# A change to a kernel

A Trainium2 kernel in raw Bass. Each change is traced through the code before it is run; then its result is given, and at the end why.

## The inputs

From the reference program:

~~~python
D_MODEL = 1024
BATCH = 1
SEQ = 256
DEPTH = 2
N_MIXERS = 2
N_SB_LAYERS = (DEPTH + 1) // 2
N_MLA_LAYERS = DEPTH // 2
Q_BLOCK = 128
EPS = 1e-6
SB_HEADS = 16
SB_HEAD_DIM = D_MODEL // SB_HEADS
MLA_HEADS = 16
MLA_Q_LORA = 256
MLA_KV_LORA = 128
MLA_NOPE_DIM = 64
MLA_ROPE_DIM = 32
MLA_V_DIM = 64
ROPE_THETA = 10000.0
D_FF = 2816
FFN_RESIDUAL_WEIGHT = 0.5
N_NORMS_PER_LAYER = 6
N_A_LAYERS = DEPTH // 2
N_B_LAYERS = DEPTH - N_A_LAYERS
PLE_DIM = 256
NORM_EPS = 1e-6
GATED_NORM_EPS = 1e-5
SSM_EXPAND = 2
D_INNER = SSM_EXPAND * D_MODEL
SSM_HEADDIM = 64
SSM_HEADS = D_INNER // SSM_HEADDIM
SSM_GROUPS = 8
SSM_HPG = SSM_HEADS // SSM_GROUPS
SSM_STATE = 128
CONV_K = 4
CONV_DIM = D_INNER + 2 * SSM_GROUPS * SSM_STATE
D_IN_PROJ = D_INNER + CONV_DIM + SSM_HEADS
SSD_CHUNK = 128
HEAD_DIM = 64
N_Q_HEADS = D_MODEL // HEAD_DIM
N_KV_HEADS = 2
Q_PER_KV = N_Q_HEADS // N_KV_HEADS
WINDOW = 128
ROT_DIM = HEAD_DIM // 4
ROPE_THETA_2 = 500000.0
PEER_HEADS = 8
N_KEYS = 128
def setup_inputs(seed=0):
    out = dict(first_inputs(seed))
    for name, value in second_inputs(seed + 1).items():
        if name != "x":
            out[name + "_2"] = value
    return out
def setup_inputs(seed=0):
    import zlib
    import numpy as np
    out = dict(_drawn_inputs(seed))
    spreads = {}
    factors = {'ssm_conv_b_2': 3.175,
     'ssm_D_2': 2.99,
     'kv_norm_2': 5.363,
     'kv_b_2': 5.688,
     'attn_norm_2': 8.0,
     'q_b_2': 8.0,
     'sinks_2': 8.0,
     'o_b_2': 15.421,
     'ple_norm_2': 6.93}
    for name, (base, spread) in spreads.items():
        noise = np.random.default_rng([zlib.crc32(name.encode()), seed]).standard_normal(out[name].shape)
        drawn = base * np.exp(spread * noise) if base else spread * noise
        out[name] = __import__('jax').numpy.asarray(drawn.astype(out[name].dtype))
    for name, factor in factors.items():
        out[name] = (out[name] * factor).astype(out[name].dtype)
    return out
~~~

## The kernel

This version passes the check below. Parts that the changes do not touch are left out, as marked.

~~~python
import concourse.bass as bass
from concourse import mybir
from contextlib import ExitStack
import numpy as np
F32 = mybir.dt.float32
F32R = mybir.dt.float32r
U32 = mybir.dt.uint32
I32 = mybir.dt.int32
ACT = mybir.ActivationFunctionType
ALU = mybir.AluOpType
AX = mybir.AxisListType
P = 128
D = 1024
T = 256
TB = T // P
KD = D // P
# ... lines 17 to 21 left out
QD = NOPE + ROPE
# ... lines 23 to 37 left out
LAYERS = ["ffn0", "sb", "ffn1", "ffn2", "mla", "ffn3", "ssm", "peer0", "ple0", "swa", "peer1", "ple1"]
PARTS = [("ffn0", 3 * FC), ("sb_qkv", 24), ("sb_out", 8), ("ffn1", 3 * FC), ("ffn2", 3 * FC),
         ("mla_in", 4), ("mla_uq", 3), ("mla_ukv", 2), ("mla_out", 8), ("ffn3", 3 * FC),
# ... lines 41 to 53 left out
FIRST_PART = {"ffn0": "ffn0", "sb": "sb_qkv", "ffn1": "ffn1", "ffn2": "ffn2", "mla": "mla_in", "ffn3": "ffn3",
              "ssm": "ssm_dt", "peer0": "peer0_q", "ple0": "ple0_proj", "kv": "swa_kv", "peer1": "peer1_q",
              "ple1": "ple1_proj"}
SPLIT_PARTS = ["ffn0", "sb_qkv", "ffn1", "ffn2", "mla_in", "ffn3", "ssm_dt", "ssm_z", "ssm_xbc", "peer0_q",
               "ple0_gate", "swa_kv", "swa_q", "peer1_q", "ple1_gate",
               "sb_out", "mla_uq", "mla_ukv", "mla_out", "ssm_out", "swa_out", "ple0_proj", "ple1_proj"]
POOL_BLOCKS = {"sb": [24 + 8], "mla": [4 + 3, 2 + 8], "ssm": [], "peer0": [SUBS],
               "ple0": [8 + 2], "kv": [10 + 8], "peer1": [SUBS], "ple1": [8 + 2],
               "ffn0": [2], "ffn1": [2], "ffn2": [2], "ffn3": [2]}
# ... lines 63 to 84 left out
OWN_OF = {"sb": ("neg_strict", 4 * P), "mla": ("neg_causal", 3 * P), "swa": ("neg_window", 3 * P + 256),
          "ssm": ("neg_after", P + 3 * SH), "ple0": ("pT0", 2 * T), "ple1": ("pT1", 2 * T),
# ... lines 87 to 109 left out
SPARE = {AT[f"peer{l}_q"] + SLOTS + i: (l, i) for l in range(2) for i in range(RING)}
SPARE_HELD = RING * BLK // EXPERT
SPARE_PICK = HELD - SPARE_HELD
HELD_BACK = {AT[f"ple{l}_gate"] + 4: PICKS * (l + 1) - 3 for l in range(2)}
EARLY_GATE = {(PH + 7, 1): 0, (PH + 7, 2): 1, (PH + 7, 4): 2, (PH + 7, 5): 3}
# ... lines 115 to 120 stand in the diff
    n_blocks = AT["end"]
    ctx = ExitStack()
    with ctx:
        def sb(name, shape, dt=F32):
            return ctx.enter_context(nc.sbuf_tensor(name, shape, dt))
# ... lines 126 to 141 left out
        rs = sb("rs", [P, 16])
# ... lines 143 to 146 left out
        ps = ctx.enter_context(nc.psum_tensor("ps", [P, 8, 512], F32))
# ... lines 148 to 163 left out
        def rounded(name, at, *dims):
# ... lines 165 to 171 left out
            return in_arena[name, at][(slice(None),) * (1 + len(dims))], at + n
        def gain(v, k):
            o = CAT["gains"][0] + v * KD + k
            return cols[:, o:o + 1]
# ... lines 176 to 182 left out
        x_ready = sem("x_ready")
        x_first = sem("x_first_tile")
# ... lines 185 to 187 left out
        xT_ready = sem("xT_ready")
        hT_a, hT_d = sem("hT_by_act"), sem("hT_by_dve")
# ... lines 190 to 193 left out
        xn, _ = region(0, TB, D)
        ang, _ = region(SPACE - 8 * D, 4, TB, 24)
        ARENA = TB * D
        S = {}
        def of(name):
            if name not in S:
                S[name] = sem(name)
            return S[name]
# ... lines 202 to 247 left out
        def ple_xT(k, b):
            return ps[:, 4 + 2 * b + k // 4, (k % 4) * P:(k % 4 + 1) * P]
# ... lines 250 to 270 left out
        def make_hi(act, b, i=None, per_turn=0):
# ... lines 272 to 274 left out
            act.activation(ring_hi[:, b % SLOTS, :], raw(b), ACT.Copy).then_inc(hi_ready, 1)
# ... lines 276 to 283 left out
        hT_by = {0: 0}
        for v_, name in enumerate(["ffn0", "sb", "ffn1", "ffn2", "mla", "ffn3", "ssm", "peer0", "ple0", "kv", "swa",
                                   "peer1", "ple1"]):
            hT_by[v_ + 1] = hT_by[v_] + KD
        def bank(k, n=1):
# ... lines 289 to 296 left out
        HALF = D // 2
        PIECES = ((0, slice(0, D)), (1, slice(0, HALF)), (1, slice(HALF, D)))
        def entering(n):
            return (LAYERS[n] if LAYERS[n] != "swa" else "kv") if n < len(LAYERS) else None
        LAST_PART = {"sb": "sb_out", "mla": "mla_out", "ssm": "ssm_out", "swa": "swa_out", "ple0": "ple0_gate", "ple1": "ple1_gate"}
        def wait_y(e, n, piece):
            if piece < 2:
                e.wait_ge(y_ready, 2 * n + piece + 1)
            elif LAYERS[n].startswith("peer"):
                e.wait_ge(of("expert_free"), PICKS * (int(LAYERS[n][-1]) + 1))
            else:
                part = LAST_PART.get(LAYERS[n], LAYERS[n])
# ... lines 309 to 315 stand in the diff
        def norm_row():
            return xn[:, 0, HALF:HALF + T]
        def late(n):
            return entering(n + 1) not in (None, "ssm")
        def wait_x(e, n, piece):
            if n < 0:
                e.wait_ge(x_loaded, 16)
            elif piece == 0:
                e.wait_ge(x_first, n + 1)
            else:
                e.wait_ge(x_ready, 2 * n + piece)
# ... lines 327 to 339 left out
        def own_before(name):
            return sum(n in OWN_OF for n in LAYERS[:LAYERS.index(name)])
# ... lines 342 to 389 left out
        def _(pe):
            ident = col("ident")
            pe.wait_ge(cols_loaded, 16)
            def turned(out, b, k):
                return pe.transpose(out, x[:, b, k * P:(k + 1) * P], ident)
            def normed_and_turned(out, b, k):
                return pe.matmul(out, x[:, b, k * P:(k + 1) * P], inverse_rms(b), start=True, stop=True)
            def first_transposes_of_x(name):
                if name == "ssm":
                    pe.wait_ge(xn_first, 1)
# ... lines 400 to 415 stand in the diff
                    last = turned(in_xT(k)[:, 0:P], 0, k)
                    if k % 2:
                        last.then_inc(of("peer_xT0"), 1)
            def unread_products(n, bank_at=7):
                for _ in range(n):
                    pe.matmul(ps[:, bank_at, 3 * P:4 * P], ident, col("ones"), start=True, stop=True)
            def transposes_of_x(name):
                if name == "ssm":
                    unread_products(7)
                first_transposes_of_x(name)
                if name != "ffn0":
                    unread_products(8 if name in ("ssm", "kv") else 2)
                second_transposes_of_x(name)
            def inverse_rows(name, bank_at):
                pe.wait_ge(of("norm_diag"), NORM_ROWS.index(name) + 1)
                for b in range(TB):
# ... lines 432 to 438 stand in the diff
                pe.matmul(dst, a[0], b[0], start=start, stop=False)
                pe.matmul(dst, a[0], b[1], start=False, stop=False)
                return pe.matmul(dst, a[1], b[0], start=False, stop=stop)
            def split_column_block(b, dst, i=None, per_turn=0, entering=None):
                wait_split(pe, b, i, per_turn)
                for k in range(KD):
                    if entering is not None:
                        wait_hT(entering, k)
                    c = slice(k * P, (k + 1) * P)
# ... lines 448 to 450 left out
            def h_tiles(k, b):
                t = slice(b * P, (b + 1) * P)
# ... lines 453 to 455 left out
            def by_rows(dst, tile, b, half, start, stop):
                return products(dst, tile, ring_parts(b, slice(half * 512, half * 512 + 512)), start, stop)
# ... lines 458 to 493 left out
            def w_tiles(k, b):
                t = slice(b * P, (b + 1) * P)
# ... lines 496 to 502 left out
            def ffn(f, name):
                v = NORM_OF[name]
# ... lines 505 to 531 left out
            def stick_breaking():
# ... lines 533 to 542 left out
                def scores(j):
# ... lines 544 to 549 left out
                    for e in range(2):
                        z, h = ps[:, 2 * (j % 2) + e, :], slice(64 * e, 64 * e + 64)
# ... lines 552 to 563 left out
                def values(j):
# ... lines 565 to 567 left out
                    for e in range(2):
                        o, a_ = ps[64 * e:64 * e + 64, 7, :], R["a"][:, e]
                        c = slice((2 * j + e) * 64, (2 * j + e) * 64 + 64)
# ... lines 571 to 585 left out
                split_row_blocks(base, KD, entering=NORM_OF["sb"])
# ... lines 587 to 602 left out
            def mla():
                transposes_of_x("mla")
                R = attention_regions(0)
                base = AT["mla_in"]
                def latent_block(m, tb):
# ... lines 608 to 610 left out
                    for k in (2 * m, 2 * m + 1):
                        if tb == 0:
                            wait_hT(NORM_OF["mla"], k)
                        last = products(ps[:, tb, 0:MLA_IN], h_tiles(k, tb),
                                        ring_parts(b, slice((k % 2) * MLA_IN, (k % 2 + 1) * MLA_IN)),
# ... lines 616 to 632 left out
                for tb in range(TB):
                    pe.wait_ge(of("mla_cTs"), tb + 1)
                    pe.wait_ge(of("mla_cTl"), tb + 1)
                    for n in range(3):
# ... lines 637 to 643 left out
                        for k in range(2):
                            last = products(ps[:, 4 * tb + n, :], c_tiles(k, tb),
                                            ring_parts(b, slice(k * 512, (k + 1) * 512)), k == 0, k == 1)
# ... lines 647 to 667 left out
            def swa():
# ... lines 669 to 671 left out
                for k in range(KD):
# ... lines 673 to 675 left out
                    wait_hT(NORM_OF["kv"], k)
# ... lines 677 to 781 left out
            def ssm():
# ... lines 783 to 786 left out
                for k in range(KD):
                    wait_hT(NORM_OF["ssm"], k)
# ... lines 789 to 801 left out
                def sums(n):
                    into = ps[:, decay_in(n), :]
# ... lines 804 to 891 left out
                def y_tiles(k, b):
                    t = slice(b * P, (b + 1) * P)
# ... lines 894 to 925 left out
            def peer(l):
                R = peer_regions()
                v = NORM_OF[f"peer{l}"]
                base, n0 = AT[f"peer{l}_q"], SUBS * l
                subkeys = split(own_columns(f"peer{l}"), 2, KEYS)
                def block_products(m, k, t):
                    c = slice(k * P, (k + 1) * P)
                    return products(query_in(m)[:, t], (ring_hi[:, (base + m) % SLOTS, c], ring_lo[:, (base + m) % SLOTS, c]),
                                    (hT_hi[:, k, t], hT_lo[:, k, t]), k == 0, k == KD - 1)
                def query_first(m, between=None):
                    wait_split(pe, base + m)
                    for k in range(KD):
# ... lines 938 to 941 left out
                        last = block_products(m, k, slice(0, P))
                    last.then_inc(of("peer_qp0"), 1)
                def key_scores_first(m):
                    pe.wait_ge(of("peer_q0"), 2 * l + m + 1)
                    if m == 0:
                        pe.wait_ge(own_loaded, 16 * (own_before(f"peer{l}") + 1))
                        pe.wait_ge(x_ready, 2 * LAYERS.index(f"peer{l}"))
                    pe.matmul(ps[:, 2 + m, 0:P], R["qT"][:, m, 0:P], subkeys[:, m, :], start=True, stop=True)\
                      .then_inc(of("peer_sp0"), 1)
                def query_second(m):
                    for k in range(KD):
                        if m == 0:
                            wait_hT(v, k)
                        last = block_products(m, k, slice(P, T))
# ... lines 956 to 973 left out
                def values(n, group):
                    tb = n // PH
                    pe.wait_ge(of("peer_diag"), group_count(l, n, group) + 1)
                    for k in range(*groups_of(n)[group]):
# ... lines 978 to 980 left out
                        lower = pe.matmul(ps[:, 2 * tb, :], diag, v[:, 0:HALF], start=first, stop=end)
                        if tb == 1 and (first or end):
                            lower.then_inc(y_ready, 1)
                        pe.matmul(ps[:, 2 * tb + 1, :], diag, v[:, HALF:D], start=first, stop=end)\
# ... lines 985 to 1011 left out
            def ple_beside_values(l, n, group):
                v, pT, first = NORM_OF[f"ple{l}"], ple_regions()[0], AT[f"ple{l}_proj"]
# ... lines 1014 to 1026 left out
                if (n, group) == (PH + 6, 2):
                    pe.wait_ge(of("ple_second_kept"), l + 1)
                    wait_x(pe, BEFORE[f"ple{l}"], 0)
                    for k in range(KD):
                        last = turned(ple_xT(k, 0), 0, k)
# ... lines 1032 to 1036 left out
                    wait_split(pe, AT[f"ple{l}_gate"] + k)
                    for half in range(2):
                        gate_product(l, k, 0, half)
            def ple(l):
                v, first = NORM_OF[f"ple{l}"], AT[f"ple{l}_gate"]
# ... lines 1042 to 1050 stand in the diff
                        last = gate_product(l, k, 1, half)
                    last.then_inc(used, 1)
                pe.wait_ge(hT_d, hT_by[v + 1])
                for b, halves in ((0, (0, 1)), (1, (0,)), (1, (1,))):
                    for k in range(TAIL, KD):
# ... lines 1056 to 1064 left out
            for name in LAYERS:
# ... lines 1066 to 1070 left out
                elif name in ("mla", "swa", "ssm"):
                    {"mla": mla, "swa": swa, "ssm": ssm}[name]()
# ... lines 1073 to 1077 left out
        def _(act):
# ... lines 1079 to 1084 left out
            def squares(parts, into=arena):
                at = 0
                for n, (src, w) in enumerate(parts):
                    junk = into[:, at:at + w]
# ... lines 1089 to 1092 left out
            def square(src, into, stat, done=None, weight=1.0):
                last = act.activation(into, src, ACT.Square, scale=1.0 / (32.0 * weight), accum_out=ss[:, stat:stat + 1])
# ... lines 1095 to 1097 left out
            def squares_of_x(n, piece):
# ... lines 1099 to 1101 left out
                elif piece == 0:
                    act.wait_ge(x_first, n + 1)
                else:
                    act.wait_ge(x_ready, 2 * n + piece)
                square(x[:, b, c], xn[:, b, c], piece, None if piece == 1 else ss_ready)
# ... lines 1107 to 1114 left out
            def squares_of_block(n, b, done=None):
                wait_x(act, n, 2 * b)
                square(x[:, b, :], xn[:, b, :], b, done)
            def statistics(n, weight=None):
# ... lines 1119 to 1124 left out
                if late(n):
# ... lines 1126 to 1134 left out
                act.activation(inverse_rms(0), col("ident"), ACT.Copy, scale=rs[:, 0:1]).then_inc(xn_first, 1)
# ... lines 1136 to 1139 left out
            def first_high_parts(n):
                name = LAYERS[n + 1]
                v, l = NORM_OF[name], int(name[-1])
                own, w = OWN_OF[name]
                act.dma_start(own_columns(name), cols_in[:, CAT[own][0]:CAT[own][0] + w]).then_inc(own_loaded, 16)
                for k in range(KD):
# ... lines 1146 to 1149 left out
                    act.activation(hT_hi[:, k, 0:P], in_xT(k)[:, 0:P], ACT.Copy, scale=gain(v, k))\
                       .then_inc(of("peer_hT0_a"), 1)
                ahead_of(n + 1, 1)
            def inverse_diagonals():
                act.wait_ge(rs_ready, made[0])
                for b in range(TB):
                    last = act.activation(inverse_rms(b), col("ident"), ACT.Copy, scale=rs[:, b:b + 1])
                last.then_inc(of("norm_diag"), 1)
            def norm_in(name):
                v = NORM_OF[name]
                if name in OWN_OF and name != "swa" and not name.startswith("ple") or name == "kv":
                    own, w = OWN_OF["swa" if name == "kv" else name]
                    act.dma_start(own_columns("swa" if name == "kv" else name),
# ... lines 1163 to 1173 stand in the diff
                        squares_of_block(-1, 0)
                    if name != "ssm":
                        squares_of_block(BEFORE[name], 1, ss_ready)
                    make_hi(act, AT[FIRST_PART[name]] + 3)
            def ffn(f, name):
# ... lines 1179 to 1206 left out
                statistics(LAYERS.index(name), 0.5)
            def stick_breaking():
# ... lines 1209 to 1223 left out
                act.activation(R["v"][:, 0, :], bank(0, 2), ACT.Copy, scale=rs[:, 0:1]).then_inc(of("sb_v_a"), 1)
                ahead(KD + 3)
                for j in range(pairs):
# ... lines 1227 to 1230 left out
                    link(act.activation(R["ez"], R["az"], ACT.Exp, scale=-1.0))
# ... lines 1232 to 1246 left out
                statistics(LAYERS.index("sb"), 1.0)
            def attention(a, R):
                pairs, n0 = HEADS // 2, a * (HEADS // 2)
                def take_q(j):
# ... lines 1251 to 1253 left out
                    if a == 0:
                        act.activation(R["qkT"][0:QD, j % 2], ps[0:QD, 0:2, :], ACT.Copy).then_inc(of("att_qk"), 1)
                    else:
                        if j >= 4:
                            act.wait_ge(of("att_pT"), n0 + j - 3)
                        act.activation(split(R["qT"][:, j % 2], TB, P), ps[:, 4:6, 384:512], ACT.Copy)\
                           .then_inc(of("att_qk"), 1)
                def exps(j):
# ... lines 1262 to 1264 left out
                    for e in range(2):
                        for tb in range(TB):
                            c = slice(0, P) if tb == 0 else slice(P, 3 * P)
# ... lines 1268 to 1276 left out
                def take_p(j):
# ... lines 1278 to 1280 left out
                    act.activation(R["pT"][:, :, :], ps[:, 4:6, 0:384], ACT.Copy).then_inc(of("att_w"), 1)
# ... lines 1282 to 1300 left out
            def mla():
                norm_in("mla")
# ... lines 1303 to 1305 left out
                def latents(tb):
# ... lines 1307 to 1311 left out
                    act.activation(R["mp"][:, tb, :], ps[:, tb, 0:MLA_IN], ACT.Copy, scale=rs[:, tb:tb + 1])\
# ... lines 1313 to 1320 left out
                def high_latents(tb):
                    act.wait_ge(of("mla_cT"), tb + 1)
                    for c in range(3):
                        g = col("q_norm")[:, c:c + 1] if c < 2 else col("kv_norm")
                        last = act.activation(R["cT"][:, 0, c, tb * P:(tb + 1) * P], ps[:, 2 + tb, c * P:(c + 1) * P],
                                              ACT.Copy, scale=g)
# ... lines 1327 to 1338 left out
                act.activation(R["q"][:, 0, :], bank(0, 3), ACT.Copy).then_inc(of("mla_q_a"), 1)
# ... lines 1340 to 1342 left out
                act.activation(split(R["k"][:, 0, :], HEADS, QD)[:, :, 0:64], kv[:, :, 0:64], ACT.Copy)
                act.activation(split(R["v"][:, 0, :], HEADS, 64), kv[:, :, 64:128], ACT.Copy)\
                   .then_inc(of("mla_kv_a"), 1)
                attention(0, R)
                statistics(LAYERS.index("mla"), 1.0)
            def swa():
                R = attention_regions(1)
                norm_in("kv")
                norm_in("swa")
# ... lines 1352 to 1356 left out
                act.activation(R["kT"][:, :, :], ps[:, 6, :].rearrange("p (g t) -> p g t", g=2), ACT.Copy)\
                   .then_inc(of("swa_kTs"), 1)
                attention(1, R)
                statistics(LAYERS.index("swa"))
            def ssm():
                R = ssm_regions()
                norm_in("ssm")
# ... lines 1364 to 1377 left out
                act.wait_ge(own_loaded, 16 * (own_before("ssm") + 1))
# ... lines 1379 to 1381 left out
                link(act.activation(R["ez"], R["az"], ACT.Exp, scale=-1.0))
# ... lines 1383 to 1405 left out
                def shifted(j):
# ... lines 1407 to 1410 left out
                    act.activation(R["acc"][:, j % 4, :], ps[:, j % 3, 0:T], ACT.Identity,
                                   scale=cols[:, o + 3:o + 4], bias=cols[:, o + 4:o + 5]).then_inc(of("conv_acc"), 1)
                def silu(j):
                    act.wait_ge(of("conv_taps"), 3 * j + 3)
                    if j < BC_TILES:
                        into = R["bc"][:, j // 2, j % 2, :]
                    else:
                        into = R["tile"][:, j % 4, :]
                        if j >= BC_TILES + 4:
                            act.wait_ge(of("ssm_xT"), (j - BC_TILES - 4) // 2 + 1)
                    act.activation(into, R["acc"][:, j % 4, :], ACT.Silu).then_inc(of("conv_done"), 1)
                def b_rows(g):
                    act.wait_ge(of("ssm_Bt"), g + 1)
                    act.activation(R["Bl"][:, g, :], ps[:, 6 + g % 2, 0:P], ACT.Copy).then_inc(of("ssm_Bl"), 1)
                def normed_group(g):
                    act.wait_ge(rs_ready, normed_from + g + 1)
                    for c in range(TB):
                        v = R["zs"][:, c, g * T:(g + 1) * T]
                        last = act.activation(v, v, ACT.Copy, scale=rs[:, 2 * g + c:2 * g + c + 1])
                    last.then_inc(of("ssm_yn"), 1)
                def state(g):
                    act.wait_ge(of("sg_y"), g + 1)
                    act.activation(R["st"][:, g % 2, :], ps[:, 6, 0:T], ACT.Copy).then_inc(of("sg_st"), 1)
                def squares_of_group(g):
                    act.wait_ge(of("sg_done"), g + 1)
                    for c in range(TB):
                        last = act.activation(R["bc"][:, g, c, :], R["zs"][:, c, g * T:(g + 1) * T], ACT.Square,
                                              scale=1.0 / 16.0, accum_out=ss[:, 2 * g + c:2 * g + c + 1])
                    last.then_inc(ss_ready, 1)
                    made[0] += 1
                def y_high(g):
                    act.wait_ge(of("ssm_yT"), g + 1)
                    for q in range(2):
                        act.activation(R["yT"][:, g, 0, q, :], ps[:, 7, q * T:(q + 1) * T], ACT.Copy,
                                       scale=col("gate_norm")[:, 2 * g + q:2 * g + q + 1]).then_inc(of("ssm_yT_a"), 1)
# ... lines 1446 to 1472 left out
                statistics(LAYERS.index("ssm"))
            def peer(l):
# ... lines 1475 to 1478 left out
                def query_first(m):
                    act.wait_ge(of("peer_qp0"), 2 * l + m + 1)
                    act.activation(R["qT"][:, m, 0:P], query_in(m)[:, 0:P], ACT.Copy).then_inc(of("peer_q0"), 1)
                def scores_first(m):
                    act.wait_ge(of("peer_sp0"), 2 * l + m + 1)
                    act.wait_ge(rs_ready, first_stat)
                    act.activation(R["s"][:, 0, m, :], ps[:, 2 + m, 0:P], ACT.Copy, scale=rs[:, 0:1])\
                       .then_inc(of("peer_s0"), 1)
                def second_high_parts():
# ... lines 1488 to 1494 stand in the diff
                    act.activation(R["qT"][:, m, P:T], query_in(m)[:, P:T], ACT.Copy).then_inc(of("peer_qT"), 1)
                def scores_second(m):
                    act.wait_ge(of("peer_sp"), n0 + m + 1)
                    act.wait_ge(rs_ready, first_stat + 1)
                    act.activation(R["s"][:, 1, m, :], ps[:, 2 + m, P:T], ACT.Copy, scale=rs[:, 1:2]).then_inc(of("peer_s"), 1)
                def scores(m):
                    act.wait_ge(of("peer_sp"), n0 + m + 1)
                    for b in range(TB):
                        last = act.activation(R["s"][:, b, m, :], ps[:, 2 + m % 2, b * P:(b + 1) * P], ACT.Copy,
                                              scale=rs[:, b:b + 1])
                    last.then_inc(of("peer_s"), 1)
                def query(m):
# ... lines 1507 to 1511 left out
                    act.activation(R["qT"][:, m % 2, :], query_in(m), ACT.Copy)\
# ... lines 1513 to 1516 left out
                def weights(n, group):
# ... lines 1518 to 1521 left out
                    for k in range(first, end):
                        last = act.activation(R["w"][:, n % 2, k:k + 1], R["g"][:, n % 2, k:k + 1], ACT.Copy,
                                              scale=R["gate"][:, n % 2, k:k + 1])
# ... lines 1525 to 1528 left out
                    for k in range(first, end):
                        last = act.activation(R["diag"][:, k % (2 * GROUP), :], col("ident"), ACT.Copy,
                                              scale=R["w"][:, n % 2, k:k + 1])
# ... lines 1532 to 1534 left out
                squares_of_block(BEFORE[f"peer{l}"], 1, ss_ready)
# ... lines 1536 to 1551 left out
                for n in range(UNITS):
# ... lines 1553 to 1564 left out
                    if n == PH + 2:
                        squares_of_x(LAYERS.index(f"peer{l}"), 0)
# ... lines 1567 to 1569 left out
                    if n == PH + 4:
                        act.wait_ge(own_loaded, 16 * (own_before(f"ple{l}") + 1))
                        act.activation(ple_regions()[0][:, 0], split(own_columns(f"ple{l}"), 2, T), ACT.Copy)\
# ... lines 1573 to 1575 left out
            def ple_beside_weights(l, n, group):
                v = NORM_OF[f"ple{l}"]
                if (n, group) == (PH + 6, 1):
                    act.wait_ge(of("ple_second"), l + 1)
                    act.activation(second_projected, bank(4, 2), ACT.Copy).then_inc(of("ple_second_kept"), 1)
                if (n, group) == (PH + 6, 3):
                    act.wait_ge(of("ple_xT0"), l + 1)
                    for k in range(KD):
                        act.activation(hT_hi[:, k, 0:P], ple_xT(k, 0), ACT.Copy, scale=gain(v, k))\
                           .then_inc(of("ple_hT0_a"), 1)
                if (n, group) in ((PH + 7, 0), (PH + 7, 1)):
                    make_hi(act, AT[f"ple{l}_gate"] + 2 + group)
            def ple(l):
# ... lines 1589 to 1595 stand in the diff
                layer = LAYERS.index(f"ple{l}")
                for b in range(TAIL, KD):
                    make_hi(act, AT[f"ple{l}_gate"] + b)
                    if b == TAIL:
                        squares_of_block(layer - 1, 1, ss_ready)
# ... lines 1601 to 1603 left out
                def gate(piece):
# ... lines 1605 to 1607 left out
                    act.activation(sg[:, b, c], bank(ple_gate_bank(b), 2)[:, c], ACT.Sigmoid, scale=rs[:, b:b + 1])\
# ... lines 1609 to 1625 left out
            for name in LAYERS:
# ... lines 1627 to 1631 left out
                elif name in ("mla", "swa", "ssm"):
                    {"mla": mla, "swa": swa, "ssm": ssm}[name]()
# ... lines 1634 to 1638 left out
        def _(dve):
# ... lines 1640 to 1648 left out
            def means(parts):
# ... lines 1650 to 1652 left out
                for a, b, scale, eps in parts:
                    last = dve.tensor_scalar(ms[:, a:b], ss[:, a:b], scale, eps, ALU.mult, ALU.add)
                last.then_inc(ms_ready, 1)
                return stats[0]
            def mean(b, eps):
# ... lines 1658 to 1660 left out
                if b == 0:
                    last = dve.tensor_scalar(ms[:, 0:1], ss[:, 0:1], 1.0, eps, ALU.mult, ALU.add)
                else:
                    last = dve.scalar_tensor_tensor(ms[:, 1:2], ss[:, 1:2], eps, ss[:, 2:3], ALU.add, ALU.add)
# ... lines 1665 to 1668 left out
            def scaled(n, piece):
                b, c = PIECES[piece]
                if n + 1 == len(LAYERS):
                    if piece == 0:
                        row_wait(1)
                    dve.scalar_tensor_tensor(xn[:, b, c], x[:, b, c], rs[:, b:b + 1], row[:, 1, c], ALU.mult, ALU.mult)\
                       .then_inc(of("result"), 1)
                elif piece == 1:
                    dve.tensor_scalar(inverse_rms(b), col("ident"), rs[:, b:b + 1], None, ALU.mult).then_inc(xn_ready, 1)
# ... lines 1678 to 1685 left out
            def means_of_x():
                return means([(0, TB, 1.0, EPS)])
            def mean_of_block(b):
                return means([(b, b + 1, 1.0, EPS)])
            def add_normed(n, weight):
# ... lines 1691 to 1700 stand in the diff
                dve.wait_ge(rs_ready, y_first)
                update(0)
                dve.wait_ge(y_squared, sum(m in ("sb", "mla") or m.startswith("ffn") for m in LAYERS[:n + 1]))
                product(1)
                if late(n):
                    first_low_part(n)
                else:
                    mean(0, EPS)
# ... lines 1709 to 1715 stand in the diff
            def add(n, y):
                def update(piece):
                    b, c = PIECES[piece]
                    wait_y(dve, n, piece)
                    dve.tensor_tensor(x[:, b, c], x[:, b, c], y(b, c), ALU.add).then_inc((x_first, x_ready)[b], 1)
                update(0)
                if n + 1 == len(LAYERS):
                    update(1)
                    dve.wait_ge(rs_ready, mean(0, EPS))
                    scaled(n, 0)
                    update(2)
                    second_half_scaled(n)
                    return
                if LAYERS[n + 1].startswith("peer"):
                    l = int(LAYERS[n + 1][-1])
                    mean_of_block(0)
                    update(1)
                    low_parts(f"peer{l}", slice(0, P), of("peer_hT0_a"), KD * l, of("peer_hT0_d"), range(KD // 2))
                    first_low_part(n)
                    low_parts(f"peer{l}", slice(0, P), of("peer_hT0_a"), KD * l, of("peer_hT0_d"), range(KD // 2, KD))
                    update(2)
                    mean_of_block(1)
                    return
                update(1)
                first_low_part(n)
                update(2)
            def low_parts(name, t, high, before, done, ks=range(KD)):
                v = NORM_OF[name]
                for k in ks:
                    if k % 2 == 0:
                        dve.wait_ge(high, before + k + 2)
                    dve.scalar_tensor_tensor(hT_lo[:, k, t], in_xT(k)[:, t], gain(v, k), hT_hi[:, k, t].bitcast(F32),
                                             ALU.mult, ALU.subtract).then_inc(done, 1)
            def add_piece(n, y, piece):
                b, c = PIECES[piece]
                wait_y(dve, n, piece)
                dve.tensor_tensor(x[:, b, c], x[:, b, c], y(b, c), ALU.add).then_inc((x_first, x_ready)[b], 1)
            def norm_in(name):
                if name in POOL_BLOCKS:
                    stats_before[name] = stats[0]
# ... lines 1756 to 1764 stand in the diff
                    means_of_x()
                    make_lo(dve, AT[name] + 3)
            def kept_row(name, bank_at):
                dve.wait_ge(of("norm_rows"), NORM_ROWS.index(name) + 1)
                dve.tensor_copy(norm_row(), ps[:, bank_at, 0:T]).then_inc(of("norm_row"), 1)
                dve.wait_ge(of("norm_row"), NORM_ROWS.index(name) + 1)
# ... lines 1771 to 1773 left out
            def ffn(f, name):
# ... lines 1775 to 1811 left out
                add_normed(LAYERS.index(name), 0.5)
            def stick_breaking():
# ... lines 1814 to 1821 left out
                dve.tensor_scalar(R["v"][:, 1, :], bank(2, 2), rs[:, 1:2], None, ALU.mult).then_inc(of("sb_v_d"), 1)
# ... lines 1823 to 1828 left out
                for j in range(pairs):
# ... lines 1830 to 1833 left out
                    dve.tensor_tensor(z, ps[:, 2 * (j % 2):2 * (j % 2) + 2, 0:384], mask, ALU.add)\
# ... lines 1835 to 1839 left out
                    dve.scalar_tensor_tensor(R["sp"], z, 0.0, R["lz"],
                                             ALU.max, ALU.add).then_inc(of("sb_sp"), 1)
# ... lines 1842 to 1853 left out
                add_normed(LAYERS.index("sb"), 1.0)
            def rotate(v, n, half, tb, at, tmp):
# ... lines 1856 to 1864 left out
                link(dve.tensor_tensor(x2, t[2], t[3], ALU.add))
            def angles():
# ... lines 1867 to 1873 left out
                for w, (lo, hi) in enumerate(((0, 16), (16, 24))):
                    for tb in range(TB):
                        last = dve.tensor_scalar(ang[:, 0, tb, lo:hi], inv[:, lo:hi],
                                                 posf[:, w * TB + tb:w * TB + tb + 1], None, ALU.mult)
                link(last)
                link(dve.tensor_scalar(a[1], a[0], float(1 / TWO_PI), MAGIC, ALU.mult, ALU.add))
                link(dve.tensor_scalar(a[2], a[1], MAGIC, None, ALU.subtract))
                for c in (c1, c2, c3):
                    link(dve.scalar_tensor_tensor(a[0], a[2], -c, a[0], ALU.mult, ALU.add))
                link(dve.tensor_scalar(a[1], a[0], 3.1415925, -3.1415925, ALU.min, ALU.max))
                link(dve.scalar_tensor_tensor(a[2], a[1], -1.0, a[1], ALU.mult, ALU.max))
                dve.tensor_scalar(a[3], a[2], -1.0, float(np.pi / 2), ALU.mult, ALU.add).then_inc(of("angle"), 1)
            def attention(a, R):
                pairs, n0 = HEADS // 2, a * (HEADS // 2)
                scale = float(QD) ** -0.5 if a == 0 else 0.125
                own_wait("swa" if a else "mla")
                neg = R["own"].unsqueeze(1).to_broadcast([P, 2, 384])
                def masked(j):
# ... lines 1892 to 1895 left out
                    dve.scalar_tensor_tensor(st, ps[:, 6:8, 0:384], scale, neg, ALU.mult, ALU.add).then_inc(of("att_st"), 1)
# ... lines 1897 to 1904 left out
                def normed(j):
                    dve.wait_ge(of("att_p"), n0 + j + 1)
                    su, p = R["su"][:, j % 2], R["p"][:, j % 2]
                    if a:
                        link(dve.tensor_tensor(su, su, R["es"][:, j % 2], ALU.add))
# ... lines 1910 to 1914 left out
                def taken(j):
# ... lines 1916 to 1918 left out
                    hi, lo = (split(R["oT"][:, part, j, :], TB, P) for part in range(2))
                    link(dve.tensor_copy(hi, y))
                    dve.tensor_tensor(lo, y, hi.bitcast(F32), ALU.subtract).then_inc(of("att_o"), 1)
# ... lines 1922 to 1931 left out
            def mla():
                dve.wait_ge(of("angle_sin"), 1)
                norm_in("mla")
                R = attention_regions(0)
                def normed_latents(tb):
                    c = 4 + 2 * tb
                    dve.wait_ge(rs_ready, means([(c, c + 1, 1.0 / QL, EPS), (c + 1, c + 2, 1.0 / KVL, EPS)]))
                    dve.tensor_scalar(R["cn"][:, tb, 0:QL], R["mp"][:, tb, 0:QL], rs[:, c:c + 1], None, ALU.mult)
                    dve.tensor_scalar(R["cn"][:, tb, QL:QL + KVL], R["mp"][:, tb, QL:QL + KVL],
                                      rs[:, c + 1:c + 2], None, ALU.mult).then_inc(of("mla_cn"), 1)
                def low_latents(tb):
                    dve.wait_ge(of("mla_cTs"), tb + 1)
                    t = slice(tb * P, (tb + 1) * P)
# ... lines 1945 to 1972 left out
                add_normed(LAYERS.index("mla"), 1.0)
            def swa():
                R = attention_regions(1)
                norm_in("kv")
                norm_in("swa")
                dve.wait_ge(rs_ready, means_of_x())
                dve.wait_ge(used, AT["swa_kv"] + 2)
                own_wait("swa")
                for tb in range(TB):
                    last = dve.scalar_tensor_tensor(R["kv"][:, tb, :], ps[:, tb, 0:256], rs[:, tb:tb + 1], R["kv_b"],
                                                    ALU.mult, ALU.add)
# ... lines 1984 to 2009 left out
            def ssm():
                R = ssm_regions()
                norm_in("ssm")
                own_wait("ssm")
# ... lines 2014 to 2020 left out
                dve.tensor_tensor(heads(R["u"]), heads(ps[:, 4, P:P + 2 * SH]), R["dt_bias"].unsqueeze(1).to_broadcast(two),
                                  ALU.add).then_inc(of("ssm_u"), 1)
# ... lines 2023 to 2050 left out
                def taps(j):
                    dve.wait_ge(of("conv_acc"), j + 1)
                    for k in range(3):
# ... lines 2054 to 2056 left out
                        dve.scalar_tensor_tensor(R["acc"][:, j % 4, d:T], ps[:, j % 3, 0:T - d], cols[:, o:o + 1],
                                                 R["acc"][:, j % 4, d:T], ALU.mult, ALU.add).then_inc(of("conv_taps"), 1)
# ... lines 2059 to 2096 left out
                def mean_of(g):
# ... lines 2098 to 2101 left out
                    dve.tensor_scalar(ms[:, c], ss[:, c], 1.0, 1e-5, ALU.mult, ALU.add).then_inc(ms_ready, 1)
# ... lines 2103 to 2141 left out
            def peer(l):
# ... lines 2143 to 2211 left out
                dve.wait_ge(hT_d, hT_by[NORM_OF[f"peer{l}"]] + KD)
# ... lines 2213 to 2247 left out
            def ple(l):
                sg = ple_regions()[1]
                def gated(b, c):
                    dve.wait_ge(of("ple_gate"), 3 * l + PIECES.index((b, c)) + 1)
# ... lines 2252 to 2275 left out
        def _(pool):
            pool.wait_ge(cols_loaded, 16)
            def powers(first, end):
                for n in range(first, end):
                    a, b = stat_cols[n]
                    pool.wait_ge(ms_ready, n + 1)
                    pool.tensor_tensor(rs[:, a:b], ms[:, a:b], col("nhalf")[:, a:b], ALU.pow).then_inc(rs_ready, 1)
# ... lines 2283 to 2337 left out
            for name, n in stats_before.items():
# ... lines 2339 to 2353 left out
                wait_x(pool, BEFORE[name], 2)
# ... lines 2355 to 2390 left out
    both = np.stack([gate[1:early + 1], up[1:early + 1], down[:early]], 1).reshape(-1, P, BLK)
    return [ups(0, 1), both, ups(early + 1, FC), down[early:]]
def weight_stream(a):
# ... lines 2394 to 2398 left out
    ssm = a["ssm_in_w_2"][0]
# ... lines 2400 to 2417 left out
    after = np.where(i <= j, f(0), neg)
# ... lines 2419 to 2457 left out
~~~

## The check

Each version is built for the chip and then run in the instruction-level simulator with its race detector on. The run must end, and the outputs must be finite and agree with the reference within bounds. A version can fail by a data race, a semaphore race, a deadlock, NaN or inf, wrong values, a read of memory that it has not written, or a refusal by the build. The simulator fills memory that was never written with NaN and refuses most reads of bytes that still belong to an earlier tile. The race detector takes semaphore waits and drains, with what follows from them, as order. Queue order serves between TensorE's matmuls and transposes, except in the row-tile case below; on another engine it does not order a compute instruction's write after an earlier compute instruction's read, whatever the distance. It also counts as data races, when nothing orders them, two engines on one PSUM bank and 32-partition quadrant, reads included; two matmuls from different row tiles of one tiling mode into one bank and quadrant; and two Pool instructions in which different Q7 cores both read or both write the same 16 partitions, the cores being counted from each operand's start partition. A wait on an engine's compute instruction covers its earlier compute instructions. Most reads of SBUF or PSUM bytes last written under another tensor's name are refused, padding included.

## Change 1, to the kernel above

~~~diff
--- before.py
+++ after.py
@@ -115,6 +115,7 @@
 BEFORE = {"ffn0": -1, "sb": 0, "ffn1": 1, "ffn2": 2, "mla": 3, "ffn3": 4, "ssm": 5, "peer0": 6, "ple0": 7, "kv": 8,
           "peer1": 9, "ple1": 10}
 NORM_ROWS = ["ffn0", "sb", "ffn1", "ffn2", "ffn3"]
+AFTER_NORMED = ["sb", "ffn1", "ffn2", "mla", "ffn3"]
 NORM_OF = {"ffn0": 0, "sb": 1, "ffn1": 2, "ffn2": 3, "mla": 4, "ffn3": 5, "ssm": 6, "peer0": 7, "ple0": 8,
            "kv": 9, "swa": 10, "peer1": 11, "ple1": 12}
 def build_program(nc, stream, experts, x_in, pos_in, cols_in, rows_in, out):
@@ -309,7 +310,9 @@
                 e.wait_ge(used, AT[part] + dict(PARTS)[part])
         def norms_before(v):
             return v - (v > NORM_OF["kv"])
-        def in_xT(k):
+        def in_xT(k, name=None):
+            if k == 0 and name in AFTER_NORMED:
+                return ps[:, 0, 0:T]
             return ps[:, 4 + k // 2, (k % 2) * T:(k % 2 + 1) * T]
         def inverse_rms(b):
             return xn[:, b, 0:P]
@@ -400,16 +403,19 @@
                 else:
                     wait_x(pe, BEFORE[name], 0)
                 for k in range(KD):
-                    (normed_and_turned if name == "ssm" else turned)(in_xT(k)[:, 0:P], 0, k)
+                    (normed_and_turned if name == "ssm" else turned)(in_xT(k, name)[:, 0:P], 0, k)
             def second_transposes_of_x(name):
                 if name == "ssm":
                     pe.wait_ge(xn_ready, 1)
                 for k in range(KD):
                     if name != "ssm" and k % 4 == 0:
-                        wait_x(pe, BEFORE[name], 1 + k // 4)
-                    last = (normed_and_turned if name == "ssm" else turned)(in_xT(k)[:, P:T], 1, k)
-                    if k % 2:
-                        last.then_inc(xT_ready, 1)
+                        if k == 0 and name in AFTER_NORMED:
+                            pe.wait_ge(of("x_quarter"), AFTER_NORMED.index(name) + 1)
+                        else:
+                            wait_x(pe, BEFORE[name], 1 + k // 4)
+                    if k == 2 and name in AFTER_NORMED:
+                        wait_x(pe, BEFORE[name], 1)
+                    (normed_and_turned if name == "ssm" else turned)(in_xT(k, name)[:, P:T], 1, k).then_inc(xT_ready, 1)
             def first_transposes_for_peer(l):
                 wait_x(pe, BEFORE[f"peer{l}"], 0)
                 for k in range(KD):
@@ -432,7 +438,7 @@
                     last = pe.matmul(ps[:, bank_at, b * P:(b + 1) * P], col("ones"), inverse_rms(b), start=True, stop=True)
                 last.then_inc(of("norm_rows"), 1)
             def wait_hT(v, k):
-                pe.wait_ge(hT_d, hT_by[v] + max(k + 1, 2))
+                pe.wait_ge(hT_d, hT_by[v] + k + 1)
             def parts_of(v):
                 return lambda k, b: (v[:, 0, k, b * P:(b + 1) * P], v[:, 1, k, b * P:(b + 1) * P])
             def products(dst, a, b, start, stop):
@@ -1042,9 +1048,7 @@
                 for k in range(KD):
                     if k % 4 == 0:
                         wait_x(pe, BEFORE[f"ple{l}"], 1 + k // 4)
-                    last = turned(ple_xT(k, 1), 1, k)
-                    if k % 2:
-                        last.then_inc(xT_ready, 1)
+                    turned(ple_xT(k, 1), 1, k).then_inc(xT_ready, 1)
                 for k in range(TAIL):
                     pe.wait_ge(hT_d, hT_by[v] + k + 1)
                     for half in range(2):
@@ -1163,11 +1167,12 @@
                                   cols_in[:, CAT[own][0]:CAT[own][0] + w]).then_inc(own_loaded, 16)
                 into = attention_regions(1)["oT"][:, 0] if name == "swa" else hT_hi
                 for k in range(KD):
-                    if k % 2 == 0 and name != "swa":
-                        act.wait_ge(xT_ready, 4 * norms_before(v) + k // 2 + 1)
+                    alone = k < 2 and name in AFTER_NORMED
+                    if name != "swa" and (alone or k % 2 == 0):
+                        act.wait_ge(xT_ready, KD * norms_before(v) + k + (1 if alone else 2))
                     if k % 2 == 0 and name == "swa":
                         act.wait_ge(hT_d, hT_by[NORM_OF["kv"]] + k + 2)
-                    act.activation(into[:, k, :], in_xT(k), ACT.Copy, scale=gain(v, k)).then_inc(hT_a, 1)
+                    act.activation(into[:, k, :], in_xT(k, name), ACT.Copy, scale=gain(v, k)).then_inc(hT_a, 1)
                 if name in FIRST_PART:
                     make_hi(act, AT[FIRST_PART[name]] + 2)
                     if name == "ffn0":
@@ -1488,7 +1493,7 @@
                     v = NORM_OF[f"peer{l}"]
                     for k in range(KD):
                         if k % 2 == 0:
-                            act.wait_ge(xT_ready, 4 * norms_before(v) + k // 2 + 1)
+                            act.wait_ge(xT_ready, KD * norms_before(v) + k + 2)
                         act.activation(hT_hi[:, k, P:T], in_xT(k)[:, P:T], ACT.Copy, scale=gain(v, k)).then_inc(hT_a, 1)
                 def query_second(m):
                     act.wait_ge(used, base + m + 1)
@@ -1589,7 +1594,7 @@
                 v = NORM_OF[f"ple{l}"]
                 for k in range(KD):
                     if k % 4 == 0:
-                        act.wait_ge(xT_ready, 4 * norms_before(v) + k // 2 + 2)
+                        act.wait_ge(xT_ready, KD * norms_before(v) + k + 4)
                     act.activation(hT_hi[:, k, P:T], ple_xT(k, 1), ACT.Copy, scale=gain(v, k)).then_inc(hT_a, 1)
                 if l == 1:
                     load_row(7, 1)
@@ -1691,10 +1696,12 @@
                 def product(piece):
                     b, c = PIECES[piece]
                     link(dve.tensor_tensor(xn[:, b, c], bank(2 * b, 2)[:, c], row[:, 0, c], ALU.mult))
+                def update_columns(b, c):
+                    return dve.scalar_tensor_tensor(x[:, b, c], xn[:, b, c], rs[:, b:b + 1], x[:, b, c],
+                                                    ALU.mult, ALU.add)
                 def update(piece):
                     b, c = PIECES[piece]
-                    dve.scalar_tensor_tensor(x[:, b, c], xn[:, b, c], rs[:, b:b + 1], x[:, b, c],
-                                             ALU.mult, ALU.add).then_inc((x_first, x_ready)[b], 1)
+                    update_columns(b, c).then_inc((x_first, x_ready)[b], 1)
                 row_wait(0)
                 y_first = mean(0, EPS / (weight * weight))
                 product(0)
@@ -1709,7 +1716,11 @@
                 y_second = mean(1, EPS / (weight * weight))
                 product(2)
                 dve.wait_ge(rs_ready, y_second)
-                update(1)
+                if late(n):
+                    update_columns(1, slice(0, T)).then_inc(of("x_quarter"), 1)
+                    update_columns(1, slice(T, HALF)).then_inc(x_ready, 1)
+                else:
+                    update(1)
                 update(2)
                 if not late(n):
                     second_half_scaled(n)
@@ -1756,9 +1767,9 @@
                 v = NORM_OF[name]
                 hi, lo = (attention_regions(1)["oT"][:, part] for part in range(2)) if name == "swa" else (hT_hi, hT_lo)
                 for k in range(KD):
-                    if k % 2 == 0:
-                        dve.wait_ge(hT_a, hT_by[v] + k + 2)
-                    dve.scalar_tensor_tensor(lo[:, k, :], in_xT(k), gain(v, k), hi[:, k, :].bitcast(F32),
+                    if k < 2 or k % 2 == 0:
+                        dve.wait_ge(hT_a, hT_by[v] + (k + 1 if k < 2 else k + 2))
+                    dve.scalar_tensor_tensor(lo[:, k, :], in_xT(k, name), gain(v, k), hi[:, k, :].bitcast(F32),
                                              ALU.mult, ALU.subtract).then_inc(hT_d, 1)
                 if name.startswith("ffn"):
                     make_lo(dve, AT[name] + 2)
~~~

### Trace

1. Hunks in order.
 - New list `AFTER_NORMED = ["sb", "ffn1", "ffn2", "mla", "ffn3"]`.
 - `in_xT(k, name)`: for k = 0 and a listed name the tile moves to `ps[:, 0, 0:T]` (bank 0); otherwise it stays in bank 4 + k//2.
 - First and second transposes take the name. For listed names, k = 0 waits `x_quarter` and k = 2 waits piece 1. Every second transpose increments `xT_ready`.
 - `wait_hT` drops from max(k+1, 2) to k+1 on `hT_d`.
 - `ple` second transposes increment `xT_ready` on every k.
 - ACT `norm_in`: waits in units of KD, with k = 0 and k = 1 alone for listed names.
 - ACT waits in `peer` and `ple` are rescaled.
 - `add_normed`: `update_columns`; for `late(n)` piece 1 is split into 0:256 (`x_quarter`) and 256:512 (`x_ready`).
 - DVE `norm_in`: waits `hT_a` at k = 0 and k = 1 separately, for every name.

2. `x_quarter` counts. `late(n)` is `entering(n + 1) not in (None, "ssm")`. The layers that call `add_normed` are n = 0 to 5, entering sb, ffn1, ffn2, mla, ffn3 and ssm. The first five are late, so `x_quarter` reaches 1 to 5. PE waits `AFTER_NORMED.index(name) + 1`, which is 1 for sb through 5 for ffn3. The order matches and no count is missing.

3. `x_ready` counts. A late layer gives one increment from `update_columns(1, slice(T, HALF))` and one from `update(2)`, two per layer as before. `wait_x(pe, n, 1)` waits 2n+1 and `wait_x(pe, n, 2)` waits 2n+2. Columns read by k = 0 and 1 are 0:256, which `x_quarter` covers; k = 2 and 3 read 256:512, under the wait at k = 2; k = 4 waits piece 2. Every column read has its wait.

4. `xT_ready` counts. Each norm now adds 8 in `second_transposes_of_x` and 8 in `ple`. `norms_before(v)` skips only swa, which makes no transposes. For sb, v = 1: k = 0 waits 9, k = 1 waits 10, k = 2 waits 12, k = 4 waits 14, k = 6 waits 16. For ffn0: 2, 4, 6, 8. In `ple`, k = 0 waits base + 4 and k = 4 waits base + 8, as half the tiles each. In `peer` k = 6 waits base + 8. The peer calls to the second transposes stand in lines left out; the old formula implies the same four pairs, now eight single increments. No wait exceeds its supply in the printed lines.

5. Is bank 0 free when the listed names write it? The first transposes start after a wait on the first-block update in the branch shown, `wait_x(pe, BEFORE[name], 0)`, that is `x_first`. `update(0)` follows `product(0)`, the DVE read of `bank(0, 2)`, and also follows `dve.wait_ge(rs_ready, y_first)`, whose statistic needs the squares of block 0. The branch above it is taken only by `ssm`. The remaining products read `bank(2, 2)`, not bank 0. So the old bank-0 readers are finished before the new writes on this path.

6. Listed names, second phase. PE finishes k = 0 in bank 0 and writes k = 1 in bank 4. ACT reads bank 0 after count 1 and bank 4 after count 2, while PE goes to bank 5. DVE reads bank 0 after `hT_a` + 1, while ACT reads bank 4 for k = 1; the banks differ. DVE reads bank 4 after `hT_a` + 2, while ACT works on bank 5. Pairs k = 2, 3 in bank 5 wait for +4, so both ACT reads are over. The staging is consistent when k = 0 sits in bank 0.

7. Does the overwriting of bank 0 by the entering layer wait for DVE? `wait_hT(v, 0)` waits `hT_by[v] + 1`, the DVE's k = 0 instruction, which is the last reader of bank 0. For `mla` the first product into `ps[:, tb, 0:MLA_IN]` with tb = 0 comes after that wait. It is ordered. `inverse_rows` takes a `bank_at` whose call is left out.

8. Unlisted names: ffn0, ssm, kv, swa. Here `in_xT(0, name)` is `ps[:, 4, 0:256]` and `in_xT(1, name)` is `ps[:, 4, 256:512]`: one bank, all 128 partitions. ACT's test is `name != "swa" and (alone or k % 2 == 0)` with `alone` False, so it waits at k = 0 and then issues k = 0 and k = 1 with nothing between them. Each increments `hT_a` by 1.

9. DVE for the same names runs `if k < 2 or k % 2 == 0:` and `dve.wait_ge(hT_a, hT_by[v] + (k + 1 if k < 2 else k + 2))`. This condition does not look at `AFTER_NORMED`. For ffn0, v = 0 and `hT_by[0] = 0`: at k = 0 it waits `hT_a` ≥ 1. That shows only that ACT's k = 0 copy is complete. DVE then reads `ps[:, 4, 0:256]` in its `scalar_tensor_tensor`, while ACT's k = 1 copy reads `ps[:, 4, 256:512]`.

10. Does anything else order ACT k = 1 against DVE k = 0? The old wait was k + 2 = 2, which covered both ACT reads. For ffn0, ACT does not wait on `hT_d` between k = 0 and k = 1. PE's increments precede both readers and cannot separate them. DVE cannot have been held to count 2 by this loop, since that wait now comes after its k = 0 read is issued. Neither direction is ordered. The columns are disjoint, but the Trainium skill's page on PSUM states that ACT and DVE touching one bank and quadrant collide, reads against reads included, whether or not the bytes differ. The check counts the same thing as a data race.

11. Does it recur? For ssm and kv the loops are the same. For swa, ACT waits on the kv `hT_d` at k = 0 only and then issues k = 0 and 1 together, while DVE again goes after +1. The earliest is ffn0, the first layer, whose call through `norm_in` is attested by `if name == "ffn0":` within it.

12. Other new operands: `update_columns(1, slice(0, T))` reads `xn` and `x` in SBUF with the `[P, 1]` scalar `rs`, as the old update did, on columns made by `product(1)`. That product is linked before the two halves. It closes.

13. Weighing: counts balance, so no deadlock is expected, and values would be right apart from collisions. The certain lack of order is ACT's k = 1 read of bank 4 against DVE's k = 0 read of bank 4 in ffn0, met before any listed name is reached. The forecast is a PSUM bank conflict reported as a data race.

Verdict before the run: it fails with a data race (chance of passing: 4 in 100).

### Result

The version failed with a data race.

~~~text
PsumBankConflict: PSUM bank conflict (core 0): DVE READ(ps) and the earlier Activation READ(ps) both use PSUM bank 4, partitions 0-31, and nothing orders them: the earlier instruction is Activation instruction #4 and engine DVE is only synchronized with Activation instructions through #3.
Prior Instruction I-9806 : ACT Activation out=[dt.float32r@hT_hi_set+256:[[2048, 128], [1, 256]]] in=[dt.float32@ps_set+2304:[[4096, 128], [1, 256]], 0, dt.float32@cols_set+553:[[851, 128], [1, 1]], 0] func=ActivationFunctionType.Copy  update:S[hT_by_act]++1
Current Instruction I-14224 : DVE TensorScalarPtr wait:S[hT_by_act]>=1 out=[dt.float32r@hT_lo_set:[[2048, 128], [1, 256]]] in=[dt.float32@ps_set+2048:[[4096, 128], [1, 256]], dt.float32@cols_set+552:[[851, 128], [1, 1]], dt.float32@hT_hi_set:[[2048, 128], [1, 256]]] op0=AluOpType.mult reverse0=False op1=AluOpType.subtract reverse1=False apply_transpose=False is_tensor_scalar_addr=False is_scalar_tensor_tensor=True is_tensor_tensor_scan=False negate_second_output=False  update:S[hT_by_dve]++1
~~~

## Trying a fix

Steps 9 and 10 found it: DVE I-14224 reads bank 4 at offset 2048 after `hT_by_act` ≥ 1, unordered with ACT I-9806 at offset 2304. Unlisted names need count 2 again. `wait_hT` made the same slip: `ffn0` likely writes bank 4 while DVE reads its second tile.

~~~diff
--- before.py
+++ after.py
@@ -439,5 +439,6 @@
                 last.then_inc(of("norm_rows"), 1)
             def wait_hT(v, k):
-                pe.wait_ge(hT_d, hT_by[v] + k + 1)
+                alone = v in [NORM_OF[name] for name in AFTER_NORMED]
+                pe.wait_ge(hT_d, hT_by[v] + max(k + 1, 1 if alone else 2))
             def parts_of(v):
                 return lambda k, b: (v[:, 0, k, b * P:(b + 1) * P], v[:, 1, k, b * P:(b + 1) * P])
@@ -1768,6 +1769,7 @@
                 hi, lo = (attention_regions(1)["oT"][:, part] for part in range(2)) if name == "swa" else (hT_hi, hT_lo)
                 for k in range(KD):
-                    if k < 2 or k % 2 == 0:
-                        dve.wait_ge(hT_a, hT_by[v] + (k + 1 if k < 2 else k + 2))
+                    alone = k < 2 and name in AFTER_NORMED
+                    if alone or k % 2 == 0:
+                        dve.wait_ge(hT_a, hT_by[v] + k + (1 if alone else 2))
                     dve.scalar_tensor_tensor(lo[:, k, :], in_xT(k, name), gain(v, k), hi[:, k, :].bitcast(F32),
                                              ALU.mult, ALU.subtract).then_inc(hT_d, 1)
~~~

Unlisted names regain the paired wait on ACT and the two-tile wait on PE, so bank 4 changes hands only after both tiles are read. Listed names keep the separate tile in bank 0 and the early start. Both restored counts are supplied without any return dependence, so no deadlock should follow. The remaining risk is a left-out user of bank 0 or bank 4, or a left-out wait on `xT_ready`, in a listed layer. Chance of passing: 80 in 100.

The patched version failed with a data race.

~~~text
PsumBankConflict: PSUM bank conflict (core 0): PE WRITE(ps) and the earlier Activation READ(ps) both use PSUM bank 4, partitions 0-31, and nothing orders them: the earlier instruction is Activation instruction #193 and engine PE is only synchronized with Activation instructions through #192. Two engines may not access one 2048-byte PSUM bank within the same 32-partition quadrant at the same time, reads included and whether or not their bytes overlap (here partitions 0-127 on Activation and 0-127 on PE): the bank is one single-ported RAM per partition and the hardware does not arbitrate. On trn2 the NEFF runs to completion and NRT reports TRAINIUM_NC_ERROR_TYPE_PSUM_COLLISION (NRT_EXEC_COMPLETED_WITH_ERR, code 1004), a colliding read can return corrupted data and a colliding Activation or DVE write is mostly dropped; measured for every pairing of a PE write, an Activation read or write and a DVE read or write in one block, clean across quadrants and across banks. Order the two with a semaphore wait, or put them on different banks. (neuron-cc's scheduler fences such pairs, in a pass co
~~~

### A second try, on top of the first

The first fault is gone, and the first try fell short: it kept the early wait in `wait_hT` for every listed name. PE, ordered only through Activation #192, writes bank 4 against the read of #193. The likely pair is ACT's k = 0 and k = 1 copies: `hT_by[v] + 1` on `hT_d` implies only the first, while tile k = 1 still lies in bank 4. The FFN results occupy banks 0 to 3, as `bank(2 * b, 2)` in `product` shows, so the first FFN column block likely goes to bank 4; its left-out call cannot be checked. The message names no layer. This repair supplies count 2 before such a write. Moving tile k = 1 elsewhere could meet products in banks 0 to 3. Only `mla` shows in print that its first product enters bank 0, so only it keeps count 1.

~~~diff
--- before.py
+++ after.py
@@ -439,5 +439,5 @@
                 last.then_inc(of("norm_rows"), 1)
             def wait_hT(v, k):
-                alone = v in [NORM_OF[name] for name in AFTER_NORMED]
+                alone = v == NORM_OF["mla"]
                 pe.wait_ge(hT_d, hT_by[v] + max(k + 1, 1 if alone else 2))
             def parts_of(v):
~~~

Before its first product, every layer but `mla` now waits for DVE's k = 1 instruction, which follows ACT's k = 1 copy, so both readers have left bank 4. In `mla` the first product touches only bank 0, whose readers precede count 1. The quarter update, the tile in bank 0 and the separate reader waits remain. Count 2 is always supplied before PE is needed, so a deadlock is unlikely. A left-out use of bank 0 or of the rescaled `xT_ready` remains the risk. Chance of passing: 82 in 100.

The patched version passed the check.

The check passes. The patch cures both conflicts by ordering the bank-4 accesses, but was not run on a chip. It gives up PE's early start for `sb` and the three late FFN layers; tying the first product to the FFN layers guessed at left-out lines. Which of these four layers needs count 2 is not shown, so the wait may be wider than the fault in some of them. "Every layer but `mla`" is false: `ple` has its own `pe.wait_ge(hT_d, hT_by[v] + k + 1)`. Count 2 in `wait_hT` for unlisted names was not tested alone.

## Why change 1 failed

The deciding rule is in the check's statement and the message: two engines on one bank and quadrant, reads included, need order. The Trainium skill's PSUM page measures the same on trn2: overlapping ScalarE and VectorE reads raise `PSUM_COLLISION` and mostly return wrong data. A chip would be harmed whenever the two overlap in time; this was not run on one.

Before the change, DVE's wait of `k + 2` at each even k covered both ACT reads of a bank. The second fault falls under the same rule, with a PE write as one party: `max(k + 1, 2)` had kept PE's first product behind both tiles of the first pair. A lower count is sound only where that product avoids every bank and quadrant still being read, or where something else orders the two.

The trace in hindsight. The forecast was right, by the true cause. Steps 8 to 10 decided it, and they hold. One wording in step 11 is off: for swa, ACT's wait on `hT_d` stands at every even k (`if k % 2 == 0 and name == "swa":`), not at k = 0 only; within the pair k = 0 and 1 the step's conclusion is unchanged. The counts recompute: `sb` waits 9, 10, 12, 14, 16, and `x_quarter` reaches 5.

Steps 4, 5 and 7 leaned in part on left-out lines. Step 7 asked only about bank 0 and did not ask whether the lowered `wait_hT` lets PE write bank 4 while tile k = 1 is still read there. The first try's run reports an unordered PE write and ACT read of bank 4, in a layer that the message does not name. That the read is of tile k = 1 is inferred; the second try, which differs only in that count, bears it out by passing. Whether the lowered wait alone would fail for unlisted names is not run.

Step 11's recurrences in ssm, kv and swa were not reached by the first run, and the patched version has none of them. It keeps tile k = 0 in bank 0 for all five listed names, `sb` and `mla` included, and passes the check.

To carry over. When a change splits a paired semaphore wait into single waits because some layers' tiles move to separate PSUM banks, check that every consumer's finer wait is limited to those layers; where two tiles still share a bank and quadrant, each engine's reads must be ordered against all of the other engine's reads there, here by making the second reader wait for both of the first engine's reads. Check the engine that writes next as well: its write must be ordered after every earlier reader of the bank and quadrant it writes, not only after the readers of the tile it consumes.
